# A change to a kernel

A Trainium2 kernel in raw Bass. Each change is traced through the code before it is run; then its result is given, and at the end why.

## The inputs

From the reference program:

~~~python
D_MODEL = 1024
BATCH = 1
SEQ = 256
DEPTH = 1
SSM_EXPAND = 2
SSM_D_INNER = SSM_EXPAND * D_MODEL
SSM_HEAD_DIM = 64
SSM_HEADS = SSM_D_INNER // SSM_HEAD_DIM
SSM_GROUPS = 4
SSM_STATE = 128
SSM_CONV = 4
SSM_CHUNK = 128
SSM_CONV_DIM = SSM_D_INNER + 2 * SSM_GROUPS * SSM_STATE
ATT_HEADS = 16
ATT_HEAD_DIM = 64
ATT_WIDTH = ATT_HEADS * ATT_HEAD_DIM
IDX_HEADS = 8
IDX_HEAD_DIM = 64
TOPK_MAX = 256
Q_BLOCK = 128
NEG_INF = -1e30
MEM_LEN = 256
X_HEADS = 4
X_HEAD_DIM = D_MODEL // X_HEADS
MOE_GROUPS = 4
MOE_EXPERTS_PER_GROUP = 8
MOE_EXPERTS = MOE_GROUPS * MOE_EXPERTS_PER_GROUP
MOE_TOPK = 2
MOE_HIDDEN = 512
EPS = 1e-6
IN_SPLIT_SIZES = (SSM_D_INNER, SSM_CONV_DIM, SSM_HEADS,
                  ATT_WIDTH, ATT_HEAD_DIM, ATT_HEAD_DIM,
                  IDX_HEADS * IDX_HEAD_DIM, IDX_HEAD_DIM, IDX_HEADS,
                  D_MODEL, D_MODEL)
D_IN_PROJ = sum(IN_SPLIT_SIZES)
kernel_name = "hybrid_ssd_dsa_hmoe_block"
~~~

The reference program's inputs, by name, type and shape:

~~~text
x: float32 [1, 256, 1024]
mem: float32 [1, 256, 1024]
norm_mix: float32 [1, 1024]
w_in: float32 [1, 1024, 8936]
conv_w: float32 [1, 3072, 4]
conv_b: float32 [1, 3072]
dt_bias: float32 [1, 32]
a_log: float32 [1, 32]
d_skip: float32 [1, 32]
ssm_norm: float32 [1, 2048]
w_ssm_out: float32 [1, 2048, 1024]
w_att_out: float32 [1, 1024, 1024]
w_mix_out: float32 [1, 1024, 1024]
norm_x: float32 [1, 1024]
norm_mem: float32 [1, 1024]
w_xq: float32 [1, 1024, 1024]
w_xkv: float32 [1, 1024, 2048]
w_xo: float32 [1, 1024, 1024]
norm_moe: float32 [1, 1024]
w_rg: float32 [1, 1024, 4]
b_rg: float32 [1, 4]
w_re: float32 [1, 1024, 32]
b_re: float32 [1, 32]
w_e_gate: float32 [1, 32, 1024, 512]
w_e_up: float32 [1, 32, 1024, 512]
w_e_down: float32 [1, 32, 512, 1024]
norm_final: float32 [1024]
~~~

## The kernel

This version passes the check below. Parts that the changes do not touch are left out, as marked.

~~~python
import concourse.bass as bass
from concourse import mybir
from contextlib import ExitStack
F32 = mybir.dt.float32
F32R = mybir.dt.float32r
I32 = mybir.dt.int32
ACT = mybir.ActivationFunctionType
ALU = mybir.AluOpType
AXX = mybir.AxisListType.X
P = 128
SEQ, D = 256, 1024
NT = SEQ // P
KT = D // P
EPS = 1e-6
D_INNER, N_STATE, N_GROUPS, SSM_HEADS, HEAD = 2048, 128, 4, 32, 64
# ... lines 16 to 18 left out
EXPERTS, GROUPS, PER_GROUP, HID = 32, 4, 8, 512
CAP = 64
PAIRS = EXPERTS // 2
MAX_PASSES = SEQ // CAP
# ... lines 23 to 28 left out
MOE_SLOTS = 8
# ... lines 30 to 32 left out
def hybrid_block(nc, x, mem, norm_mix, w_in, conv_w, conv_b, dt_bias, a_log, d_skip, ssm_norm,
# ... lines 34 to 36 left out
    with ctx:
        def sb(name, shape, dt=F32):
            return ctx.enter_context(nc.sbuf_tensor(name, shape, dt))
        def sem(name):
            return ctx.enter_context(nc.semaphore(name))
# ... lines 42 to 48 stand in the diff
            at[region] = base + total
            total += kb * KB
        ctx.enter_context(nc.sbuf_tensor("arena", [P, (total + 64) // 4], F32))
        def place(name, shape, region, dt=F32, skip=0):
            return nc.alloc_sbuf_tensor_at(name, shape, dt, offset=at[region] + skip)
        raw_w = place("raw_w", [P, RING, UNIT], "raw")
        lo_w = place("lo_w", [P, RING, UNIT], "raw", F32R)
        hi_w = place("hi_w", [P, HI_RING, UNIT], "hi", F32R)
        zs = place("zs", [P, 16, SEQ], "zs")
        y_hi = place("y_hi", [P, 16, SEQ], "zs", F32R)
        gates = place("gates", [P, 16, SEQ], "gates")
        xdt = place("xdt", [P, NT, D_INNER], "xdt")
        ysT = place("ysT", [P, 16, SEQ], "ys")
        y_lo = place("y_lo", [P, 16, SEQ], "ys", F32R)
        bc = place("bc", [P, 8, SEQ], "bc")
        a_hi = place("a_hi", [P, 8, SEQ], "bc", F32R)
        qT = place("qT", [P, 8, SEQ], "q")
        a_lo = place("a_lo", [P, 8, SEQ], "q", F32R)
        xres = place("xres", [P, NT, D], "x")
        u_lo = place("u_lo", [P, KT, SEQ], "x", F32R)
        u_hi = place("u_hi", [P, KT, SEQ], "u", F32R)
        outb = place("outb", [P, NT, D], "ys")
        def two_halves(name, *places):
            return [place(f"{name}_{h}", [P, 2048], region, skip=kb * KB) for h, (region, kb) in enumerate(places)]
        moe_slot = [two_halves("gate_a", ("zs", 0), ("zs", 8)), two_halves("gate_b", ("gates", 0), ("gates", 8)),
                    two_halves("up_a", ("xdt", 0), ("xdt", 8)), two_halves("up_b", ("raw", 24), ("raw", 32)),
# ... lines 75 to 89 stand in the diff
        tri = sb("tri", [P, P])
        ones = sb("ones", [P, P])
        iota64 = sb("iota64", [P, CAP])
        prm = sb("prm", [P, 448])
        wr = sb("wr", [P, KT, 36])
        st = sb("st", [P, 480])
        flat_xdt = xdt[:, :, :].rearrange("p a b -> p (a b)")
        flat_ys = ysT[:, :, :].rearrange("p a b -> p (a b)")
        flat_work = work[:, :, :].rearrange("p a b -> p (a b)")
        flat_qi = qiT[:, :, :].rearrange("p a b -> p (a b)")
# ... lines 100 to 102 left out
        kxT = flat_xdt[:, 0:2048].rearrange("p (k t) -> p k t", k=KT)
        vx = memn
        xn1 = flat_ys[:, 2048:4096].rearrange("p (i d) -> p i d", i=NT)
        qxT = flat_ys[:, 0:2048].rearrange("p (k t) -> p k t", k=KT)
        xn2 = xn1
        tT = qxT
        raw = flat_work[:, 0:3 * 260].rearrange("p (n w) -> p n w", n=3)
        cacc = flat_work[:, 780:780 + 512].rearrange("p (n w) -> p n w", n=2)
        rel = flat_work[:, 1536:1536 + 1536].rearrange("p (n w) -> p n w", n=2)
        prob = work[:, 0:4, :]
        probT = work[:, 4:6, :]
        albi = flat_qi[:, 0:768].rearrange("p (h w) -> p h w", h=2)
        seg = work[:, 0:4, :]
        mdec = work[:, 4:8, :]
        ysq = flat_work[:, 3072:3072 + 512].rearrange("p (n w) -> p n w", n=2)
        pX = flat_work[:, 0:2048].rearrange("p (n w) -> p n w", n=4)
        pXT = flat_work[:, 2048:3072].rearrange("p (n w) -> p n w", n=2)
        tr_tmp = flat_work[:, 3584:4608].rearrange("p (n w) -> p n w", n=2)
        mix_tmp = flat_work[:, 512:1024].rearrange("p (n w) -> p n w", n=2)
        rs_bc = flat_work[:, 0:256]
# ... lines 123 to 125 left out
        g_mix, g_mem, g_x, g_moe = (prm[:, 136 + 8 * i:144 + 8 * i] for i in range(4))
# ... lines 127 to 133 left out
        dA = prm[:, 384:448].rearrange("p (i h) -> p i h", i=NT)
        flat_cb = cbm[:, :, :].rearrange("p a b -> p (a b)")
        cwrow = flat_cb[0:24, 0:512]
        prow = flat_cb[0:40, 768:896]
# ... lines 138 to 154 stand in the diff
        bank = [ctx.enter_context(nc.psum_tensor(f"bank{i}", [P, 512], F32)) for i in range(8)]
        acc_bank = [[bank[0], bank[1]], [bank[6], bank[7]]]
        landed = [sem(f"landed{s}") for s in range(RING)]
        moe_landed = [[sem(f"moe_landed{s}_{h}") for h in range(2)] for s in range(MOE_SLOTS)]
        hi_done = sem("hi_done")
        lo_done = sem("lo_done")
# ... lines 161 to 176 left out
        xn_ready = sem("xn_ready")
# ... lines 178 to 203 left out
        gn_ms, gn_rstd = sem("gn_ms"), sem("gn_rstd")
        xs_ready, xmx_ready, xexp_done, xpn_ready, xpt_ready, xpt_evac, xo_ready, xo_evac = (
            sem(n) for n in ("xs_ready", "xmx_ready", "xexp_done", "xpn_ready", "xpt_ready", "xpt_evac",
                             "xo_ready", "xo_evac"))
# ... lines 208 to 215 stand in the diff
            sem(n) for n in ("moe_done", "f_ssq", "f_ms", "f_rstd", "f_out", "stored"))
        GATE, UP, DOWN = (0, 6), 2, 4
        steps = (["k", "ki", "tm0", "tm1"] + [f"qi{b}" for b in range(4)] + [f"bc{b}" for b in range(8)]
# ... lines 219 to 223 left out
        STEP = {s: n for n, s in enumerate(steps)}
# ... lines 225 to 231 left out
        def cols(w, c0, n):
            return w[0, :, c0:c0 + n].rearrange("(p t) n -> p t n", t=KT)
        def rows(w, half, c0):
            return w[0, 512 * half:512 * half + 512, c0:c0 + 512].rearrange("(t p) n -> p t n", p=P)
        units, LAST_STEP = [("kk", None, KT), ("tm", None, KT)], {"kk": "ki", "tm": "tm1"}
        for kind, w, c0, n in (("qi", w_in, C_QI, 2), ("bc", w_in, C_B, 4), ("xs", w_in, C_XS, 8), ("q", w_in, C_Q, 4),
# ... lines 238 to 240 left out
            for j in range(n):
# ... lines 242 to 251 left out
                else:
                    units.append((f"{kind}{j}", cols(w, c0 + 256 * j, 256), KT))
# ... lines 254 to 257 left out
        UN = {u[0]: n for n, u in enumerate(units)}
        PIECES = [[(0, C_K, HEAD), (HEAD, C_K, HEAD), (2 * HEAD, C_KI, HEAD), (3 * HEAD, C_KI, HEAD)],
                  [(SM_V, C_V, HEAD), (SM_WI, C_WI, IDX_HEADS), (SM_DT, C_DT, SSM_HEADS)]]
        def unit_len(n):
            return KT * TM_W if n == UN["tm"] else UNIT
# ... lines 263 to 283 left out
        def _(sp):
            def load_half(s, e, w, h):
                t = HID * D // P // w.shape[3]
                src = w[0:1, bass.ds(e, 1), :, :].rearrange("o e (p t) n -> p (o e t) n", p=P)
                sp.dma_start(moe_slot[s][h][:, :].rearrange("p (t n) -> p t n", t=t // 2),
                             src[:, t // 2 * h:t // 2 * h + t // 2, :])\
                    .then_inc(moe_landed[s][h], 16)
# ... lines 291 to 293 left out
            small_dmas = [(prow[0:24, :], conv_b[0, :].rearrange("(b p) -> b p", p=P)),
# ... lines 295 to 297 left out
                          (dtb, dt_bias[0:1, :].to_broadcast([P, SSM_HEADS])),
                          (alog, a_log[0:1, :].to_broadcast([P, SSM_HEADS])),
                          (g_mem, norm_mem[0, :].rearrange("(p t) -> p t", t=KT)),
                          (g_x, norm_x[0, :].rearrange("(p t) -> p t", t=KT)),
                          (g_moe, norm_moe[0, :].rearrange("(p t) -> p t", t=KT)),
# ... lines 303 to 309 left out
            sp.dma_start(g_mix, norm_mix[0, :].rearrange("(p t) -> p t", t=KT)).then_inc(gmix_in, 16)
# ... lines 311 to 333 left out
            def load_two(kind, pair, w, used, turns):
                for h in range(2):
                    sp.wait_ge(used, 2 * turns - 1 + h)
# ... lines 337 to 384 left out
        def _(pool):
# ... lines 386 to 437 left out
            for m in LOW_ON_POOL:
                pool.wait_ge(hi_done, m + 1)
                nc.gpsimd.tensor_tensor(lo_w[:, m % RING, :], raw_w[:, m % RING, :],
                                        hi_w[:, m % HI_RING, :].bitcast(F32), ALU.subtract).then_inc(lo_pool, 1)
# ... lines 442 to 455 left out
            pool.wait_ge(cb_done, N_GROUPS)
            pool.wait_ge(prm_ready, 2)
            for b in range(SSM_HEADS // 2):
                for a in range(2):
# ... lines 460 to 465 left out
                    nc.gpsimd.tensor_tensor(mdec[:, 2 * ((b + 1) % 2) + a, :], seg[:, 2 * (b % 2) + a, :],
                                            cbm[:, h // 8, :], ALU.mult).then_inc(m_ready, 1)
# ... lines 468 to 471 left out
        def _(act):
# ... lines 473 to 526 left out
            def evac(name, dst, scale=1.0, src=None):
# ... lines 528 to 532 left out
                nc.scalar.activation(dst, src, ACT.Copy, scale=scale).then_inc(evac_act, 1)
# ... lines 534 to 541 left out
            for name, d in (("k", kz), ("ki", kiz)):
# ... lines 543 to 545 left out
                nc.scalar.activation(d[64:128, 1, :], bank[n % 2][64:128, 0:SEQ], ACT.Copy).then_inc(evac_act, 1)
# ... lines 547 to 565 left out
            def conv_out(n):
                act.wait_ge(conv_done, n + 1)
                dst = bc[:, n, :] if n < 8 else ysT[:, n - 8, :]
                nc.scalar.activation(dst, cacc[:, n % 2, :], ACT.Silu).then_inc(conv_silu, 1)
# ... lines 570 to 590 left out
            def values_hi(b):
                act.wait_ge(pv_ready, b + 1)
                nc.scalar.activation(a_hi[:, b, :], bank[6 + b % 2][:, 0:SEQ], ACT.Copy).then_inc(pv_evac, 1)
# ... lines 594 to 614 left out
            def gated_hi(b):
                act.wait_ge(yg_ready, b + 1)
                nc.scalar.activation(y_hi[:, b, :], ysT[:, b, :], ACT.Copy, scale=sgain[:, b:b + 1])\
# ... lines 618 to 629 left out
            nc.scalar.activation(zs[:, :, :], zs[:, :, :], ACT.Silu).then_inc(zsilu, 1)
# ... lines 631 to 653 left out
            for b in range(8):
                split_hi_through(UN[f"so{b}"] + 2)
                if b >= 1:
                    act.wait_ge(mix_ready, b)
                    nc.scalar.activation(a_hi[:, b - 1, :], mix_tmp[:, (b - 1) % 2, :], ACT.Copy).then_inc(mix_hi, 1)
            act.wait_ge(mix_ready, 8)
            nc.scalar.activation(a_hi[:, 7, :], mix_tmp[:, 1, :], ACT.Copy).then_inc(mix_hi, 1)
# ... lines 661 to 673 left out
            for h in range(X_HEADS):
# ... lines 675 to 682 left out
                if h >= 1:
                    for c in range(2):
                        act.wait_ge(xo_ready, 2 * (h - 1) + c + 1)
                        nc.scalar.activation(a_hi[:, 2 * (h - 1) + c, :], bank[6 + c][:, 0:SEQ], ACT.Copy)\
                            .then_inc(xo_evac, 1)
            for c in range(2):
                act.wait_ge(xo_ready, 2 * (X_HEADS - 1) + c + 1)
                nc.scalar.activation(a_hi[:, 2 * (X_HEADS - 1) + c, :], bank[6 + c][:, 0:SEQ], ACT.Copy)\
# ... lines 691 to 696 stand in the diff
            nc.scalar.activation(rt[:, 96:98], rt[:, 96:98], ACT.Exp).then_inc(rexp_done, 1)
# ... lines 698 to 710 stand in the diff
                for c in range(2):
                    last = nc.scalar.activation(junk[:, 2 * i + c, :], acc_bank[i][c][:, :], ACT.Square,
                                                accum_out=st[:, 128 + 2 * i + c:129 + 2 * i + c])
                last.then_inc(f_ssq, 1)
# ... lines 715 to 718 left out
        def _(dve):
# ... lines 720 to 724 left out
            tt, ts_, stt = nc.vector.tensor_tensor, nc.vector.tensor_scalar, nc.vector.scalar_tensor_tensor
            group, split, split_groups = [0], [0], [0]
            def split_lo_through(n):
                while split[0] <= min(n, len(units) - 1):
# ... lines 729 to 734 left out
                    tt(lo_w[:, m % RING, 0:w], raw_w[:, m % RING, 0:w], hi_w[:, m % HI_RING, 0:w].bitcast(F32),
                       ALU.subtract).then_inc(lo_done, 1)
# ... lines 737 to 740 left out
            def norm_rows(n, src, dst):
# ... lines 742 to 746 left out
                for i in range(NT):
                    ts_(dst[:, i, :], src[:, i, :], st[:, c + 2 + i:c + 3 + i], None, ALU.mult).then_inc(xn_ready, 1)
            def columns_of(i, gain, hiT, loT, tiles=1):
                def low(i, q, g):
                    dve.wait_ge(tr_hi, g + 1)
                    blk = (slice(None), slice(4 * q, 4 * q + 4), slice(P * i, P * i + P))
                    tt(loT[blk], tr_tmp[:, g % 2, :].rearrange("p (k t) -> p k t", k=4), hiT[blk].bitcast(F32),
                       ALU.subtract).then_inc(tr_evac, 1)
                before = None
                for ii in range(i, i + tiles):
                    for q in range(2):
# ... lines 758 to 761 left out
                        ps = bank[2 + g % 2][:, :].rearrange("p (k t) -> p k t", k=4)
                        gb = gain[:, 4 * q:4 * q + 4].unsqueeze(2).to_broadcast([P, 4, P])
                        tt(tr_tmp[:, g % 2, :].rearrange("p (k t) -> p k t", k=4), ps, gb, ALU.mult)\
                            .then_inc(tr_gain, 1)
                        if before is not None:
# ... lines 767 to 770 left out
            def columns_f32(i, gain, dstT):
                for q in range(2):
                    g = group[0]
                    dve.wait_ge(tr_ready, g + 1)
                    tt(dstT[:, 4 * q:4 * q + 4, P * i:P * i + P],
                       bank[2 + g % 2][:, :].rearrange("p (k t) -> p k t", k=4),
                       gain[:, 4 * q:4 * q + 4].unsqueeze(2).to_broadcast([P, 4, P]), ALU.mult).then_inc(tr_evac, 1)
# ... lines 778 to 792 left out
            hb = dtb.unsqueeze(1).to_broadcast([P, NT, SSM_HEADS])
            link(tt(r, small_tm[:, :, SM_DT - SM_V:SM_DT - SM_V + SSM_HEADS], hb, ALU.add))
            link(ts_(dt, r, 0.0, None, ALU.max))
            stt(e1, dt, -2.0, r, ALU.mult, ALU.add).then_inc(dt_exp_in, 1)
# ... lines 797 to 829 left out
            def topk_round(i):
                lo, hi = ((0, 128), (128, 384))[i]
# ... lines 832 to 835 left out
            def cb_out(g):
                dve.wait_ge(cb_ready, g + 1)
                ps = bank[4 + g % 2]
                tt(cbm[:, g, 0:128], ps[:, 0:128], tri[:, :], ALU.mult)
                nc.vector.tensor_copy(cbm[:, g, 128:256], ps[:, 128:256])
                tt(cbm[:, g, 256:384], ps[:, 256:384], tri[:, :], ALU.mult).then_inc(cb_done, 1)
# ... lines 842 to 849 left out
            for n in range(24):
# ... lines 851 to 860 left out
                stt(cbuf, rb[:, 0:256], cw[:, 0, ch:ch + 1], cbuf, ALU.mult, ALU.add).then_inc(conv_done, 1)
# ... lines 862 to 867 left out
            for j in range(4):
# ... lines 869 to 872 left out
                if j == 1:
                    link(ts_(selm[:, :], isc[:, :], TAKEN, -1.0, ALU.is_equal, ALU.add))
                    stt(selm[:, :], selm[:, :], -NEG, caus[:, :], ALU.mult, ALU.add).then_inc(mask_ready, 1)
# ... lines 876 to 963 left out
            def att_gate(b):
# ... lines 965 to 968 left out
                tt(gates[:, 8 + b, :], bank[n % 2][:, 0:SEQ], gates[:, 8 + b, :], ALU.mult).then_inc(evac_dve, 1)
            for b in range(8):
                att_gate(b)
                if b == 1:
                    dve.wait_ge(ssq_mm, 16)
                    link(ts_(rs_bc, bank[2][:, 0:SEQ], 1.0 / D_INNER, EPS, ALU.mult, ALU.add))
# ... lines 975 to 983 left out
            for b in range(8):
# ... lines 985 to 993 left out
                tt(m, bank[n % 2][:, 0:SEQ], gates[:, b, :], ALU.mult).then_inc(evac_dve, 1)
# ... lines 995 to 997 left out
                tt(a_lo[:, b, :], m, a_hi[:, b, :].bitcast(F32), ALU.subtract).then_inc(mix_lo, 1)
            def residual_and_norm(prefix, nn, dst, between=None):
                split_lo_through(UN[f"{prefix}00"] + 2)
                for c in range(2):
                    for i in range(NT):
# ... lines 1003 to 1007 left out
                        if between is not None and c == 1 and i == 1:
                            between()
                        if c == 1:
# ... lines 1011 to 1015 left out
                            ts_(dst[:, i, :], xres[:, i, :], r, None, ALU.mult).then_inc(xn_ready, 1)
# ... lines 1017 to 1025 left out
            def cross_lo(h):
                for c in range(2):
                    b = 2 * h + c
                    dve.wait_ge(xo_evac, b + 1)
                    tt(a_lo[:, b, :], bank[6 + c][:, 0:SEQ], a_hi[:, b, :].bitcast(F32), ALU.subtract)\
# ... lines 1031 to 1046 left out
                nc.vector.tensor_copy(pXT[:, 0, 0:256], bank[2][:, 0:256])
                nc.vector.tensor_copy(pXT[:, 1, 0:256], bank[2][:, 256:512]).then_inc(xpt_evac, 1)
                if h >= 1:
                    cross_lo(h - 1)
# ... lines 1051 to 1063 stand in the diff
            glog = L[:, :, 0:4]
            gmx = rt[:, 72:74]
            ge = rt[:, 80:88].rearrange("p (i n) -> p i n", i=NT)
            dexp = rt[:, 96:98]
# ... lines 1068 to 1076 left out
            def over(v, n):
                return v.unsqueeze(2).to_broadcast([P, NT, n])
            def first_max(dst, src, rev, n, vmax):
                link(nc.vector.tensor_reduce(out=vmax, in_=src, axis=AXX, op=ALU.max))
                link(tt(dst, src, over(vmax, n), ALU.is_equal))
                link(tt(dst, dst, rev.unsqueeze(1).to_broadcast([P, NT, n]), ALU.mult))
# ... lines 1083 to 1085 left out
            tt(ge, glog, over(gmx, GROUPS), ALU.subtract).then_inc(rexp_in, 1)
            link(ts_(oh2[:, :, 0:4], oh_g, -1.0, -NEG, ALU.add, ALU.mult))
            link(tt(em.rearrange("p i (g e) -> p i g e", g=GROUPS),
                    L[:, :, 4:36].rearrange("p i (g e) -> p i g e", g=GROUPS),
                    oh2[:, :, 0:4].unsqueeze(3).to_broadcast([P, NT, GROUPS, PER_GROUP]), ALU.add))
            first_max(oh1, em, rev32, EXPERTS, v1)
            link(stt(em, oh1, 3 * NEG, em, ALU.mult, ALU.add))
            first_max(oh2, em, rev32, EXPERTS, v2)
            tt(dexp, v2, v1, ALU.subtract).then_inc(rexp_in, 1)
# ... lines 1095 to 1100 left out
            link(nc.vector.reciprocal(tmp2, tmp2))
            link(tt(v1, pg, tmp2, ALU.mult))
            link(tt(v2, v1, dexp, ALU.mult))
            link(tt(oh1, oh1, over(v1, EXPERTS), ALU.mult))
# ... lines 1105 to 1111 stand in the diff
            dve.wait_ge(rpos, 1)
            link(tt(pm, bank[5][:, 0:64].rearrange("p (i n) -> p i n", i=NT), msk, ALU.mult))
            link(ts_(pos_all[:, :, 0:EXPERTS], pm, -1.0, None, ALU.add))
            select(0)
            for k in range(1, MAX_PASSES):
                ts_(pos_all[:, :, EXPERTS * k:EXPERTS * k + EXPERTS], pm, -1.0 - CAP * k, None, ALU.add)
            link(nc.vector.tensor_reduce(out=rt[:, 500:501], in_=bank[5][:, 64:96], axis=AXX, op=ALU.max))
            link(ts_(rt[:, 501:502], rt[:, 500:501], CAP + 0.5, 1.0, ALU.is_gt, ALU.add))
            for k in range(2, MAX_PASSES):
                link(stt(rt[:, 501:502], rt[:, 500:501], CAP * k + 0.5, rt[:, 501:502], ALU.is_gt, ALU.add))
            ts_(n_it[:, 0:1], rt[:, 501:502], float(PAIRS), None, ALU.mult)
# ... lines 1123 to 1154 stand in the diff
                    .then_inc(f_ms, 1)
            dve.wait_ge(gainf_in, 16)
            for i in range(NT):
                dve.wait_ge(f_rstd, i + 1)
                for c in range(2):
                    last = stt(outb[:, i, 512 * c:512 * c + 512], acc_bank[i][c][:, :], st[:, 136 + i:137 + i],
# ... lines 1161 to 1163 left out
        def _(pe):
            mm, tp = nc.tensor.matmul, nc.tensor.transpose
# ... lines 1166 to 1169 left out
            def product(dst, left, right, first, last):
                mm(dst, left[0], right[0], start=first, stop=False)
                mm(dst, left[0], right[1], start=False, stop=False)
                return mm(dst, left[1], right[0], start=False, stop=last)
            u_parts, m_parts, a_parts, y_parts = (u_hi, u_lo), (u_hi, m_lo), (a_hi, a_lo), (y_hi, y_lo)
            def transposes_of(xn, i, split=True):
                pe.wait_ge(xn_ready, group[0] // 2 + 1)
                for q in range(2):
# ... lines 1178 to 1180 left out
                    for k in range(4):
                        last = tp(bank[2 + g % 2][:, P * k:P * k + P], xn[:, i, 4 * q + k::KT], ident[:, :])
# ... lines 1183 to 1192 left out
            def fm_step(name, w, c0, act_parts, nk=KT):
                b = bank_of(name)
                for k in range(nk):
                    last = product(b[:, 0:SEQ], [x[:, k, c0:c0 + P] for x in w], [x[:, k, :] for x in act_parts],
                                   k == 0, k == nk - 1)
                last.then_inc(proj_ready, 1)
            def tm_steps(prefix, c, act_parts, sem=None, halves=None):
                banks = {}
                for half in range(2):
                    w = use_unit(f"{prefix}{c}{half}")
                    if sem is not None:
# ... lines 1204 to 1220 left out
            for i in range(NT):
                b = bank_of(f"tm{i}")
                for k in range(KT):
                    last = product(b[:, 0:TM_W], [x[:, k, P * i:P * i + P] for x in u_parts],
                                   [x[:, k, :] for x in w], k == 0, k == KT - 1)
                last.then_inc(proj_ready, 1)
            pe.wait_ge(prm_in, 16 * N_PRM)
            for k in range(CONV_K):
                tp(bank[4][:, 24 * k:24 * k + 24], cwrow[:, k::CONV_K], ident[0:24, 0:24])
            tp(bank[4][:, 96:136], prow[:, :], ident[0:40, 0:40])
            mm(bank[5][:, 0:16], sel2[:, :], drow[:, :], start=True, stop=True).then_inc(prm_tr, 1)
            def indexer(b):
# ... lines 1233 to 1237 left out
                mm(bank[4][:, 0:256].rearrange("p (a s) -> p a s", a=2), qiT[:, b, 0:P], kiz[:, :, 0:P],
                   start=True, stop=True)
                mm(bank[5][:, :].rearrange("p (a s) -> p a s", a=2), qiT[:, b, P:SEQ], kiz[:, :, :],
# ... lines 1241 to 1253 left out
            for b in range(16):
# ... lines 1255 to 1257 left out
                if b == 3:
# ... lines 1259 to 1261 left out
                    mm(bank[6][:, 64:96], ones[:, :], dA[:, 0, :], start=True, stop=True).then_inc(acs_ready, 1)
# ... lines 1263 to 1282 left out
            def scores(b):
                wait_evac(pe, f"q{b}")
                if b == 0:
                    pe.wait_ge(cb_done, N_GROUPS)
# ... lines 1287 to 1397 left out
            def x_scores(h):
                for i in range(NT):
# ... lines 1400 to 1403 left out
                    for c in range(2):
                        last = mm(bank[4 + i][:, 0:256], qxT[:, 2 * h + c, P * i:P * i + P], kxT[:, 2 * h + c, :],
# ... lines 1406 to 1408 left out
            for h in range(X_HEADS):
# ... lines 1410 to 1414 left out
                for m in range(2):
                    for i in range(NT):
                        last = tp(bank[2][:, 256 * m + P * i:256 * m + P * i + P],
                                  pX[:, 2 * (h % 2) + i, P * m:P * m + P], ident[:, :])
                last.then_inc(xpt_ready, 1)
                pe.wait_ge(xpt_evac, h + 1)
                for c in range(2):
# ... lines 1422 to 1425 left out
                    for m in range(2):
                        f0 = 256 * h + P * c
                        last = mm(bank[6 + c][:, 0:SEQ], vx[:, m, f0:f0 + P], pXT[:, m, 0:256],
# ... lines 1429 to 1433 left out
            for i in range(NT):
                transposes_of(xn2, i, split=False)
                pe.wait_ge(tr_evac, 14 + 2 * i)
                for k in range(KT):
                    last = mm(bank[4][:, 36 * i:36 * i + 36], tT[:, k, P * i:P * i + P], wr[:, k, :],
                              start=(k == 0), stop=(k == KT - 1))
            last.then_inc(rl_ready, 1)
            wait_evac(pe, "xo11")
            def residual_sum(i, c):
                return mm(acc_bank[i][c][:, :], ident[:, :], xres[:, i, 512 * c:512 * c + 512], start=True,
                          stop=False, skip_group_check=True)
# ... lines 1445 to 1448 left out
            mm(bank[5][:, 0:32], tri[:, :], m_t[:, 0, :], start=True, stop=True)
            mm(bank[5][:, 32:64], ones[:, :], m_t[:, 0, :], start=True, stop=False)
            mm(bank[5][:, 32:64], tri[:, :], m_t[:, 1, :], start=False, stop=True)
# ... lines 1452 to 1463 stand in the diff
                        pe.wait_ge(moe_landed[slot + a][h], 16 * turns)
                    for k in range(KT // 2 * h, KT // 2 * h + KT // 2):
                        for a in range(2):
                            w = moe_slot[slot + a][h][:, :].rearrange("p (t n) -> p t n", t=KT // 2)
# ... lines 1468 to 1486 stand in the diff
                                w = moe_slot[DOWN + a][h][:, :].rearrange("p (t n) -> p t n", t=2)
# ... lines 1488 to 1528 stand in the diff
_OUTS = [((1, 256, 1024), "float32")]
def kernel(**inputs):
    import numpy as _np
# ... lines 1532 to 1540 left out
    for i, (shape, dtype) in enumerate(_OUTS):
# ... lines 1542 to 1546 left out
~~~

## The check

Each version is built for the chip and then run in the instruction-level simulator with its race detector on. The run must end, and the outputs must be finite and agree with the reference within bounds. A version can fail by a data race, a semaphore race, a deadlock, NaN or inf, wrong values, a read of memory that it has not written, or a refusal by the build. The simulator fills memory that was never written with NaN and refuses most reads of bytes that still belong to an earlier tile.

## Change 1, to the kernel above

~~~diff
--- before.py
+++ after.py
@@ -42,7 +42,7 @@
         ctx.enter_context(nc.allow_non_contiguous_dma(reason="a few small parameter vectors"))
         KB = 1024
         sizes = (("raw", 40), ("hi", 24), ("zs", 16), ("gates", 16), ("xdt", 16), ("ys", 16), ("bc", 8), ("q", 8),
-                 ("x", 8), ("u", 8), ("work", 18))
+                 ("x", 8), ("u", 8), ("work", 18), ("misc", 20))
         base = (nc.sbuf_base + 63) // 64 * 64
         at, total = {}, 0
         for region, kb in sizes:
@@ -75,15 +75,16 @@
                     two_halves("down_a", ("raw", 0), ("raw", 8)), two_halves("down_b", ("hi", 16), ("raw", 16)),
                     two_halves("gate_c", ("bc", 0), ("q", 0)), two_halves("gate_d", ("x", 0), ("u", 0))]
         moe_buf = place("moe_buf", [P, 4096], "hi")
-        cbm = sb("cbm", [P, N_GROUPS, 384])
-        qiT = sb("qiT", [P, 4, SEQ])
-        kz = sb("kz", [P, 2, SEQ])
-        kiz = sb("kiz", [P, 2, SEQ])
+        qiT = place("qiT", [P, 4, SEQ], "misc")
+        kz = place("kz", [P, 2, SEQ], "misc", skip=4 * KB)
+        kiz = place("kiz", [P, 2, SEQ], "misc", skip=6 * KB)
+        isc, selm, dist, caus = (place(n, [P, 384], "misc", skip=8 * KB + 1536 * i)
+                                 for i, n in enumerate(("isc", "selm", "dist", "caus")))
+        cbm = place("cbm", [P, N_GROUPS, 384], "misc", skip=14 * KB)
+        xn_hi = place("xn_hi", [P, NT, KT, P], "misc", F32R)
+        xn_lo = place("xn_lo", [P, NT, KT, P], "misc", F32R, skip=8 * KB)
+        comb_all = place("comb_all", [P, NT, MAX_PASSES * EXPERTS], "misc", skip=16 * KB)
         small_tm = sb("small_tm", [P, NT, TM_W])
-        isc = sb("isc", [P, 384])
-        selm = sb("selm", [P, 384])
-        dist = sb("dist", [P, 384])
-        caus = sb("caus", [P, 384])
         work = place("work", [P, 12, 384], "work")
         m_lo = place("m_lo", [P, KT, SEQ], "work", F32R, skip=6 * KB)
         ident = sb("ident", [P, P])
@@ -138,17 +139,17 @@
         sel2 = sb("sel2", [2, P])
         drow = sb("drow", [2, 16])
         n_it = sb("n_it", [P, 3], I32)
-        pos_all = sb("pos_all", [P, NT, MAX_PASSES * EXPERTS + 2])
-        comb_all = flat_cb[:, 0:NT * (MAX_PASSES * EXPERTS + 2)].rearrange("p (i n) -> p i n", i=NT)
+        pos_all = sb("pos_all", [P, NT, MAX_PASSES * EXPERTS + 4])
         bias3 = pos_all[:, 0, 0:96].rearrange("p (k h) -> p k h", k=3)
-        xg = moe_buf[:, 0:1024].rearrange("p (k j) -> p k j", k=KT)
-        yj = moe_buf[:, 1024:2048]
+        xg = place("xg", [P, KT, 4 * CAP], "ys", skip=8 * KB)
+        y_pair_hi = place("y_pair_hi", [P, 2, 512], "hi", F32R)
+        y_pair_lo = place("y_pair_lo", [P, 2, 512], "hi", F32R, skip=4 * KB)
         hs = moe_buf[:, 2048:2560]
         hh = moe_buf[:, 2560:3072]
         hT = moe_buf[:, 3072:3584].rearrange("p (k j) -> p k j", k=4)
-        S = flat_work[:, 0:256].rearrange("p (i a j) -> p i a j", i=NT, a=2)
-        Sw = flat_work[:, 256:512].rearrange("p (i a j) -> p i a j", i=NT, a=2)
-        SwT = flat_work[:, 512:768].rearrange("p (i t) -> p i t", i=NT)
+        slot_w = moe_buf[:, 3584:3586]
+        S = place("S", [P, NT, 4, CAP], "work", F32R)
+        ST = [place(f"ST{o}", [P, NT, P], "work", F32R, skip=(2 + o) * KB) for o in range(2)]
         gain_f = flat_work[:, 1024:2048]
         junk = moe_buf[:, 0:2048].rearrange("p (n w) -> p n w", n=4)
         rt = flat_work[:, 3072:4096]
@@ -208,8 +209,10 @@
         rl_ready, rexp_in, rexp_done, rmask, rpos = (
             sem(n) for n in ("rl_ready", "rexp_in", "rexp_done", "rmask", "rpos"))
         route_ready = sem("route_ready")
-        m_sel, m_gath, m_xg, m_silu, m_h, m_tr, m_ht, m_st, m_y0, m_y1, m_sw = (
-            sem("moe_" + n) for n in ("sel", "gathered", "xg", "silu", "h", "transposed", "hT", "swT", "y_act", "y_dve", "sw"))
+        m_sel, m_gath, m_xg, m_silu, m_h, m_tr, m_ht, m_ts, m_st, m_yhi, m_ylo, m_sc = (
+            sem("moe_" + n) for n in ("selected", "gathered", "xg", "silu", "h", "transposed", "hT", "slots_turned", "slots_out",
+                                      "y_hi", "y_lo", "scattered"))
+        xn_hi_done, xn_lo_done = sem("xn_hi_done"), sem("xn_lo_done")
         gate_used, up_used, down_used = sem("gate_used"), sem("up_used"), sem("down_used")
         residual_in = sem("residual_in")
         moe_done, f_ssq, f_ms, f_rstd, f_out, stored = (
@@ -691,6 +694,10 @@
                     .then_inc(xo_evac, 1)
             split_hi_through(UN["xo00"] + 2)
             norm_stats_by_tile("xo", 3, xn2)
+            for i in range(NT):
+                act.wait_ge(xn_ready, 7 + i)
+                nc.scalar.activation(xn_hi[:, i, :, :], xn2[:, i, :].rearrange("p (c k) -> p k c", k=KT), ACT.Copy)\
+                    .then_inc(xn_hi_done, 1)
             act.wait_ge(rexp_in, 1)
             nc.scalar.activation(rt[:, 80:88], rt[:, 80:88], ACT.Exp).then_inc(rexp_done, 1)
             act.wait_ge(rexp_in, 2)
@@ -698,13 +705,19 @@
             act.wait_ge(xpt_ready, X_HEADS)
             act.dma_start(gain_f, norm_final.rearrange("(o d) -> o d", o=1).to_broadcast([P, D]))\
                 .then_inc(gainf_in, 16)
+            def silu_and_y_hi(n, gates_seen):
+                act.wait_ge(gate_used, gates_seen)
+                nc.scalar.activation(hs, bank[4][:, :], ACT.Silu).then_inc(m_silu, 1)
+                act.wait_ge(down_used, 2 * n + 2)
+                for c in range(2):
+                    nc.scalar.activation(y_pair_hi[:, c, :], bank[2 + c][:, :], ACT.Copy).then_inc(m_yhi, 1)
+            silu_and_y_hi(0, 2)
+            silu_and_y_hi(1, 4)
             act.wait_ge(route_ready, 1)
-            n_iter = act.value_load(n_it[0:1, 0:1], min_val=PAIRS, max_val=PAIRS * MAX_PASSES)
-            with act.Fori(0, n_iter) as i:
-                act.wait_ge(up_used, 2 * i + 2)
-                nc.scalar.activation(hs, bank[4][:, :], ACT.Silu).then_inc(m_silu, 1)
-                act.wait_ge(down_used, 2 * i + 2)
-                nc.scalar.activation(yj[:, 0:512], bank[2][:, :], ACT.Copy).then_inc(m_y0, 1)
+            n_twice = act.value_load(n_it[0:1, 2:3], min_val=PAIRS // 2, max_val=PAIRS // 2 * MAX_PASSES)
+            with act.Fori(1, n_twice) as j:
+                for o in range(2):
+                    silu_and_y_hi(2 * j + o, 4 * j + 2 * o + 2)
             warm_sqrt()
             for i in range(NT):
                 act.wait_ge(moe_done, i + 1)
@@ -1051,13 +1064,19 @@
             cross_lo(X_HEADS - 1)
             residual_and_norm("xo", 3, xn2, lambda: columns_f32(0, g_moe, tT))
             columns_f32(1, g_moe, tT)
-            iota_b = iota64[:, :].unsqueeze(1).to_broadcast([P, 2, CAP])
-            def select(col):
+            iota_b = iota64[:, :].unsqueeze(1).to_broadcast([P, 4, CAP])
+            def select(turn):
                 for i in range(NT):
-                    pc = pos_all[:, i, bass.ds(col, 2)].unsqueeze(2).to_broadcast([P, 2, CAP])
+                    pc = pos_all[:, i, bass.ds(4 * turn, 4)].unsqueeze(2).to_broadcast([P, 4, CAP])
                     last = tt(S[:, i, :, :], iota_b, pc, ALU.is_equal)
                 last.then_inc(m_sel, 1)
+            def rows_lo(i):
+                dve.wait_ge(xn_hi_done, i + 1)
+                tt(xn_lo[:, i, :, :], xn2[:, i, :].rearrange("p (c k) -> p k c", k=KT), xn_hi[:, i, :, :].bitcast(F32),
+                   ALU.subtract).then_inc(xn_lo_done, 1)
             L = rt[:, 0:72].rearrange("p (i n) -> p i n", i=NT)
+            for i in range(NT):
+                rows_lo(i)
             dve.wait_ge(rl_ready, 1)
             link(tt(L, bank[4][:, 0:72].rearrange("p (i n) -> p i n", i=NT),
                     brt.unsqueeze(1).to_broadcast([P, NT, 36]), ALU.add))
@@ -1105,7 +1124,6 @@
             link(tt(oh2, oh2, over(v2, EXPERTS), ALU.mult))
             link(tt(cmb, oh1, oh2, ALU.add))
             nc.vector.memset(pos_all[:, :, MAX_PASSES * EXPERTS:], -1000.0)
-            nc.vector.memset(comb_all[:, :, MAX_PASSES * EXPERTS:], 0.0)
             for k in range(MAX_PASSES):
                 last = nc.vector.tensor_copy(comb_all[:, :, EXPERTS * k:EXPERTS * k + EXPERTS], cmb)
             link(last)
@@ -1123,32 +1141,43 @@
             ts_(n_it[:, 2:3], rt[:, 501:502], float(PAIRS // 2), None, ALU.mult)
             nc.vector.tensor_copy(n_it[:, 1:2], rt[:, 501:502]).then_inc(route_ready, 1)
             dve.wait_ge(route_ready, 1)
-            def gathered_out(n):
-                dve.wait_ge(m_gath, n)
-                for q in range(2):
-                    gb = g_moe[:, 4 * q:4 * q + 4].unsqueeze(2).to_broadcast([P, 4, P])
-                    last = tt(xg[:, 4 * q:4 * q + 4, :], bank[2 + q][:, :].rearrange("p (k j) -> p k j", k=4), gb,
-                              ALU.mult)
-                last.then_inc(m_xg, 1)
-            n_iter = dve.value_load(n_it[0:1, 0:1], min_val=PAIRS, max_val=PAIRS * MAX_PASSES)
-            gathered_out(1)
-            with dve.Fori(0, n_iter) as it:
-                dve.wait_ge(m_sel, it + 1)
-                for i in range(NT):
-                    cc = comb_all[:, i, bass.ds(2 * it, 2)].unsqueeze(2).to_broadcast([P, 2, CAP])
-                    last = tt(Sw[:, i, :, :], S[:, i, :, :], cc, ALU.mult)
-                last.then_inc(m_sw, 1)
-                dve.wait_ge(m_sw, it + 1)
-                select(2 * it + 2)
-                dve.wait_ge(m_silu, it + 1)
-                tt(hh, hs, bank[5][:, :], ALU.mult).then_inc(m_h, 1)
-                gathered_out(it + 2)
-                dve.wait_ge(m_tr, it + 1)
+            def gathered_out(turn):
+                for q in range(4):
+                    dve.wait_ge(m_gath, 4 * turn + q + 1)
+                    gb = g_moe[:, 2 * q:2 * q + 2].unsqueeze(2).to_broadcast([P, 2, 4 * CAP])
+                    tt(xg[:, 2 * q:2 * q + 2, :], bank[2 + q % 2][:, :].rearrange("p (k j) -> p k j", k=2), gb,
+                       ALU.mult).then_inc(m_xg, 1)
+            def slots_out(n, o, scattered=None):
+                dve.wait_ge(m_ts, n + 1)
+                if scattered is not None:
+                    dve.wait_ge(m_sc, scattered)
+                nc.vector.tensor_copy(ST[o][:, :, :], bank[2][:, 0:256].rearrange("p (i t) -> p i t", i=NT))
+                for a in range(2):
+                    last = nc.vector.tensor_copy(slot_w[64 * a:64 * a + 64, o:o + 1], bank[2][64 * a:64 * a + 64, 256 + a:257 + a])
+                last.then_inc(m_st, 1)
+            def pair_of_experts(n, o, turn, scattered):
+                slots_out(n, o, scattered)
+                if o == 1:
+                    select(turn + 1)
+                dve.wait_ge(m_st, n + 1)
+                dve.wait_ge(m_silu, n + 1)
+                dve.wait_ge(up_used, 2 * n + 2)
+                stt(hh, hs, slot_w[:, o:o + 1], bank[5][:, :], ALU.mult, ALU.mult).then_inc(m_h, 1)
+                dve.wait_ge(m_tr, n + 1)
                 nc.vector.tensor_copy(hT[:, :, :], bank[4][:, :].rearrange("p (k j) -> p k j", k=4)).then_inc(m_ht, 1)
-                nc.vector.tensor_copy(SwT[:, :, :], bank[5][:, 0:256].rearrange("p (i t) -> p i t", i=NT))\
-                    .then_inc(m_st, 1)
-                dve.wait_ge(down_used, 2 * it + 2)
-                nc.vector.tensor_copy(yj[:, 512:1024], bank[3][:, :]).then_inc(m_y1, 1)
+                if o == 1:
+                    gathered_out(turn + 1)
+                for c in range(2):
+                    dve.wait_ge(down_used, 2 * n + 2)
+                    dve.wait_ge(m_yhi, 2 * n + 1 + c)
+                    tt(y_pair_lo[:, c, :], bank[2 + c][:, :], y_pair_hi[:, c, :].bitcast(F32), ALU.subtract).then_inc(m_ylo, 1)
+            gathered_out(0)
+            pair_of_experts(0, 0, 0, None)
+            pair_of_experts(1, 1, 0, None)
+            n_twice = dve.value_load(n_it[0:1, 2:3], min_val=PAIRS // 2, max_val=PAIRS // 2 * MAX_PASSES)
+            with dve.Fori(1, n_twice) as j:
+                for o in range(2):
+                    pair_of_experts(2 * j + o, o, j, 2 * j + o - 1)
             for i in range(NT):
                 dve.wait_ge(f_ssq, i + 1)
                 inverse_mean(st[:, 136 + i:137 + i], st[:, 128 + 2 * i:129 + 2 * i], st[:, 129 + 2 * i:130 + 2 * i])\
@@ -1452,12 +1481,17 @@
             mm(bank[5][:, 64:96], ones[:, :], m_t[:, 0, :], start=True, stop=False)
             mm(bank[5][:, 64:96], ones[:, :], m_t[:, 1, :], start=False, stop=True).then_inc(rpos, 1)
             residual_sum(1, 1).then_inc(residual_in, 1)
-            def gather():
-                for k in range(KT):
-                    for i in range(NT):
-                        last = mm(bank[2 + k // 4][:, P * (k % 4):P * (k % 4) + P], xn2[:, i, k::KT],
-                                  S[:, i, :, :], start=(i == 0), stop=(i == NT - 1))
-                last.then_inc(m_gath, 1)
+            def gather(turn):
+                pe.wait_ge(m_sel, turn + 1)
+                for q in range(4):
+                    if q >= 2:
+                        pe.wait_ge(m_xg, 4 * turn + q - 1)
+                    for k in (2 * q, 2 * q + 1):
+                        for i in range(NT):
+                            for part in (xn_hi, xn_lo):
+                                last = mm(bank[2 + q % 2][:, 256 * (k % 2):256 * (k % 2) + 256], part[:, i, k, :], S[:, i, :, :],
+                                          start=(i == 0 and part is xn_hi), stop=(i == NT - 1 and part is xn_lo))
+                    last.then_inc(m_gath, 1)
             def first_layer(ps, slot, turns, used):
                 for h in range(2):
                     for a in range(2):
@@ -1468,19 +1502,24 @@
                             last = mm(ps[64 * a:64 * a + 64, :], xg[:, k, CAP * a:CAP * a + CAP],
                                       w[:, k % (KT // 2), :], start=(k == 0), stop=(k == KT - 1))
                     last.then_inc(used, 1)
-            def transposes_and_down(it):
-                pe.wait_ge(m_h, it + 1)
-                for k in range(4):
-                    tp(bank[4][:, P * k:P * k + P], hh[:, k::4], ident[:, :])
-                pe.wait_ge(m_sw, it + 1)
+            def slots_turned(n, o):
                 for i in range(NT):
-                    last = tp(bank[5][:, P * i:P * i + P], Sw[:, i, :, :], ident[:, :])
-                last.then_inc(m_tr, 1)
-                pe.wait_ge(m_xg, it + 2)
-                pe.wait_ge(m_ht, it + 1)
+                    tp(bank[2][:, P * i:P * i + P], S[:, i, 2 * o:2 * o + 2, :].bitcast(F32), ident[:, :])
+                for i in range(NT):
+                    last = mm(bank[2][:, 256:258], S[:, i, 2 * o:2 * o + 2, :].bitcast(F32), comb_all[:, i, bass.ds(2 * n, 2)],
+                              start=(i == 0), stop=(i == NT - 1))
+                last.then_inc(m_ts, 1)
+            def scatter(o, i, done):
+                for c in range(2):
+                    for y in (y_pair_hi, y_pair_lo):
+                        last = mm(acc_bank[i][c][:, :], ST[o][:, i, :], y[:, c, :], start=False, stop=False,
+                                  skip_group_check=True)
+                if done is not None:
+                    last.then_inc(done, 1)
+            def second_layer(n):
                 for h in range(2):
                     for a in range(2):
-                        pe.wait_ge(moe_landed[DOWN + a][h], 16 * it + 16)
+                        pe.wait_ge(moe_landed[DOWN + a][h], 16 * n + 16)
                     for c in range(2):
                         for k in (2 * h, 2 * h + 1):
                             for a in range(2):
@@ -1488,41 +1527,45 @@
                                 last = mm(bank[2 + c][64 * a:64 * a + 64, :], hT[:, k, CAP * a:CAP * a + CAP],
                                           w[:, k % 2, 512 * c:512 * c + 512], start=(k == 0), stop=(k == 3))
                     last.then_inc(down_used, 1)
-            def scatter(n, done=None):
-                pe.wait_ge(m_y0, n)
-                pe.wait_ge(m_y1, n)
-                pe.wait_ge(m_st, n)
-                for i in range(NT):
-                    for c in range(2):
-                        last = mm(acc_bank[i][c][:, :], SwT[:, i, :], yj[:, 512 * c:512 * c + 512],
-                                  start=False, stop=False, skip_group_check=True)
-                    if done is not None:
-                        last.then_inc(done, 1)
-            def pair_of_experts(it, j, odd):
-                pe.wait_ge(m_st, it)
-                pe.wait_ge(m_xg, it + 1)
-                first_layer(bank[4], GATE[odd], j + 1, gate_used)
-                scatter(it)
-                first_layer(bank[5], UP, it + 1, up_used)
-                pe.wait_ge(m_sel, it + 2)
-                gather()
-                transposes_and_down(it)
-            pe.wait_ge(m_sel, 1)
-            gather()
-            pe.wait_ge(m_xg, 1)
-            first_layer(bank[4], GATE[0], 1, gate_used)
-            first_layer(bank[5], UP, 1, up_used)
-            pe.wait_ge(m_sel, 2)
-            gather()
-            transposes_and_down(0)
-            pair_of_experts(1, 0, 1)
+            def pair_of_experts(n, o, turn, first=False):
+                if not first:
+                    pe.wait_ge(m_ht, n)
+                if o == 0:
+                    pe.wait_ge(m_xg, 4 * turn + 4)
+                first_layer(bank[4], GATE[o], turn + 1, gate_used)
+                if not first:
+                    pe.wait_ge(m_yhi, 2 * n)
+                    pe.wait_ge(m_ylo, 2 * n)
+                slots_turned(n, o)
+                first_layer(bank[5], UP, n + 1, up_used)
+                if not first:
+                    scatter(1 - o, 0, None)
+                pe.wait_ge(m_h, n + 1)
+                for k in range(4):
+                    last = tp(bank[4][:, P * k:P * k + P], hh[:, k::4], ident[:, :])
+                last.then_inc(m_tr, 1)
+                if not first:
+                    scatter(1 - o, 1, m_sc)
+                pe.wait_ge(m_st, n + 1)
+                if o == 1:
+                    gather(turn + 1)
+                    pe.wait_ge(m_xg, 4 * turn + 8)
+                pe.wait_ge(m_ht, n + 1)
+                second_layer(n)
+            pe.wait_ge(xn_lo_done, NT)
+            gather(0)
+            pair_of_experts(0, 0, 0, True)
+            pair_of_experts(1, 1, 0)
             pe.wait_ge(route_ready, 1)
             n_iter = pe.value_load(n_it[0:1, 0:1], min_val=PAIRS, max_val=PAIRS * MAX_PASSES)
             n_twice = pe.value_load(n_it[0:1, 2:3], min_val=PAIRS // 2, max_val=PAIRS // 2 * MAX_PASSES)
             with pe.Fori(1, n_twice) as j:
-                for odd in range(2):
-                    pair_of_experts(2 * j + odd, j, odd)
-            scatter(n_iter, moe_done)
+                for o in range(2):
+                    pair_of_experts(2 * j + o, o, j)
+            pe.wait_ge(m_yhi, 2 * n_iter)
+            pe.wait_ge(m_ylo, 2 * n_iter)
+            for i in range(NT):
+                scatter(1, i, moe_done)
 _INS = ["x", "mem", "norm_mix", "w_in", "conv_w", "conv_b", "dt_bias", "a_log", "d_skip", "ssm_norm",
         "w_ssm_out", "w_att_out", "w_mix_out", "norm_x", "norm_mem", "w_xq", "w_xkv", "w_xo", "norm_moe",
         "w_rg", "b_rg", "w_re", "b_re", "w_e_gate", "w_e_up", "w_e_down", "norm_final"]
~~~

### Trace

1. Hunks in order.
- `sizes` gains `("misc", 20)`. `qiT`, `kz`, `kiz`, `isc`, `selm`, `dist`, `caus` and `cbm` move there, overlaid by new `xn_hi`, `xn_lo` and `comb_all`.
- `pos_all` grows to 132 columns. `xg` goes to `ys` +8 KB as [P,8,256]. `y_pair_hi` and `y_pair_lo` go to `hi` +0 and +4 KB. `slot_w`, a four-expert `S` and two `ST` buffers replace `Sw` and `SwT`.
- Semaphores: `m_ts`, `m_yhi`, `m_ylo`, `m_sc`, `xn_hi_done`, `xn_lo_done` arrive; `m_y0`, `m_y1`, `m_sw` go.
- ACT: copies to `xn_hi`; `silu_and_y_hi` twice peeled, then a loop.
- DVE: `select(turn)`, `rows_lo`, `gathered_out`, `slots_out`, `pair_of_experts`; a memset of `comb_all` padding is dropped.
- PE: `gather(turn)` over banks 2 and 3, `slots_turned`, `scatter`, `second_layer`, the pair body, the tail.

2. Space. The old separate buffers were 6 + 4 + 2 + 2 + 6 = 20 KB, and `misc` is 20 KB. `pos_all` adds 2·2·4 = 16 bytes. No meaningful growth.

3. Misc overlay. `xn_hi` is 2·8·128·4 = 8 KB at 0, `xn_lo` covers 8–16 KB, and `comb_all` 16–17 KB. They are disjoint. The old tenants belong to the indexer, attention and SSM phases, before `xn_ready` reaches 7. `prow` lies at 17 KB, beyond `comb_all`.

4. Is `xg` safe over `xn2`? `xn2` is `flat_ys[:, 2048:4096]`, the same `ys` 8–16 KB. `gather` now reads `xn_hi` and `xn_lo`. `rows_lo` waits `xn_hi_done`, so ACT's reads are over, and the PE transposes are covered by `tr_ready`. `gathered_out(0)` writes only after `m_gath`, which follows `pe.wait_ge(xn_lo_done, NT)`. That closes.

5. Operands. The gather multiplies F32R by F32R; the slot transpose and the `comb_all` product bitcast `S` to F32 against F32 operands. The scatter is F32R on both sides with N = 512, one bank. All PE inputs are SBUF and all outputs PSUM. `stt(hh, hs, slot_w, bank[5])` has one PSUM tensor input. No refusal appears.

6. Bounds. With 32·4 = 128 columns, the last turn is 31 at most, and `select(32)` reads 128..131 of 132, filled by the memset at -1000. `comb_all` is read at 2n, 2n+1 with n at most 63, so up to 127. The dropped padding is not needed.

7. Counts. Pair 0: PE waits `m_xg` 4, which `gathered_out(0)` supplies. ACT waits `gate_used` 2, then `down_used` 2. Pair 1: PE waits `m_ht` 1, then `m_yhi` 2 and `m_ylo` 2, given by pair 0. `gather(1)` needs `m_sel` 2 from `select(1)`, issued by DVE right after `slots_out(1)`; its q=2 waits `m_xg` 5, the first copy of turn 1. Then PE waits `m_xg` 8 and `m_ht` 2. Pair 2 (j=1): ACT waits `gate_used` 4+0+2 = 6, and DVE waits `m_sc` 1, given in pair 1 by the scatter of pair 0. The last pair n_iter-1 leaves `m_yhi` at 2·n_iter, matching the tail. No cycle.

8. Banks 2 and 3. `slots_turned` writes bank 2 after `m_yhi` and `m_ylo` of the previous pair. `second_layer` and the next gather follow `m_st`, so DVE's `slots_out` has left bank 2; in odd pairs `second_layer` also follows `m_xg` 4·turn+8, so `gathered_out` has left it too. DVE's read of bank 2 for `y_pair_lo` starts after `m_yhi` 2n+1, while ACT has moved to bank 3. Its bank 3 read waits 2n+2. No collision here. Bank 4 is rewritten after `m_ht`, bank 5 after `m_h`.

9. `ST[o]` at pair n is rewritten after `m_sc` n-1, the scatter of pair n-2, the last user of that parity. `S` is rewritten by `select(turn + 1)` after `m_ts` of the odd pair, whose wait also covers earlier gathers because matmuls complete in program order. `y_pair_hi` at pair n is rewritten after `down_used` 2n+2, which PE reaches after both scatters of n-1. In the loop, these buffers close.

10. Does each pair read its own gathered rows? `xg` has 256 columns, four experts of 64, since `gather` streams all of `S[:, i, :, :]`. `first_layer` keeps `xg[:, k, CAP * a:CAP * a + CAP]` with a in 0, 1. It takes no `o` or column offset; for n = 1 it is called with GATE[1] = slot 6 and still reads columns 0..127. Experts 2 and 3 are thus applied to rows gathered for experts 0 and 1, while `slots_turned(1, 1)` builds scatter positions from `S[:, i, 2:4, :]`. Rows of one pair land on tokens of another. That is finite but wrong on every odd pair.

11. The tail of `hi`. Is `y_pair_hi` free when ACT starts the final squares? `junk` is still `moe_buf[:, 0:2048]` as four blocks of 512. ACT runs `act.wait_ge(moe_done, i + 1)` and then writes `junk[:, 2 * i + c, :]`. For i = 0 this is floats 0..1023, bytes 0–4095 of `hi`. `y_pair_hi` is [P,2,512] at `hi` +0, exactly those bytes.

12. PE's tail: `scatter(1, 0, moe_done)` attaches the first increment to its fourth matmul. `scatter(1, 1, moe_done)` follows with no wait, reading `y_pair_hi[:, 0, :]` and then `y_pair_hi[:, 1, :]`. ACT passes at `moe_done` 1 and overwrites `junk[:, 0, :]` while PE streams those bytes. The only ordering signal for the second scatter is `moe_done` 2, which ACT awaits only for i = 1. Before the change, `yj` sat at floats 1024..2047, touched only by i = 1's junk, and so was covered by `moe_done` 2; the new placement loses that. The accumulator banks themselves differ (0/1 read, 6/7 written), so this is an SBUF write against a read.

13. The Trainium skill's architecture overview says engines run independently unless a semaphore orders them and calls unsynchronised access to one memory a real hazard. Nothing orders this pair on any schedule, and four 512-column matmuls leave ample time for overlap.

14. Ranking. Both faults are certain. The wrong slice in step 10 starts earlier, but it is finite and visible only when outputs are compared. The unordered overwrite of `y_pair_hi` is met by the race detector during the run, before that comparison. The forecast is a data race at the tail, with wrong values standing behind it.

Verdict before the run: it fails with a data race (chance of passing: 2 in 100).

### Result

The version failed with a data race.

~~~text
RaceCondition: Single-core race (core 0)
WRITE(moe_buf_82) without proper synchronization with prior op READ(y_pair_hi_97) which is PE instruction #4719, but this WRITE is only synchronized with PE instructions through #4718.
Prior Instruction I-7722 :  PE Matmult out=[dt.float32@bank6_set:[[512, 128], [1, 512]]] in=[dt.float32r@y_pair_hi_97_set:[[1024, 128], [1, 512]], dt.float32r@ST1_101_set+128:[[256, 128], [1, 128]]] start_tensor_calc=False stop_tensor_calc=False tile_size=(128, 128) tile_position=(0, 0) 
Current Instruction I-1880 : ACT Activation wait:S[moe_done]>=1 out=[dt.float32@moe_buf_82_set:[[4096, 128], [1, 512]], dt.float32@st_set+128:[[480, 128], [1, 1]]] in=[dt.float32@bank0_set:[[512, 128], [1, 512]], 0, 1, 0] func=ActivationFunctionType.Square 
~~~

## Trying a fix

Steps 11 and 12 found it: `junk` is the message's `moe_buf_82`, its WRITE passing at `moe_done` 1, and #4719 is an unordered read of `y_pair_hi_97` with `ST1`. Awaiting `moe_done` NT supplies the order without new placement. Step 10's wrong `xg` columns are mended too.

~~~diff
--- before.py
+++ after.py
@@ -721,5 +721,5 @@
             warm_sqrt()
             for i in range(NT):
-                act.wait_ge(moe_done, i + 1)
+                act.wait_ge(moe_done, NT)
                 for c in range(2):
                     last = nc.scalar.activation(junk[:, 2 * i + c, :], acc_bank[i][c][:, :], ACT.Square,
@@ -1493,5 +1493,5 @@
                                           start=(i == 0 and part is xn_hi), stop=(i == NT - 1 and part is xn_lo))
                     last.then_inc(m_gath, 1)
-            def first_layer(ps, slot, turns, used):
+            def first_layer(ps, slot, turns, used, o):
                 for h in range(2):
                     for a in range(2):
@@ -1500,5 +1500,5 @@
                         for a in range(2):
                             w = moe_slot[slot + a][h][:, :].rearrange("p (t n) -> p t n", t=KT // 2)
-                            last = mm(ps[64 * a:64 * a + 64, :], xg[:, k, CAP * a:CAP * a + CAP],
+                            last = mm(ps[64 * a:64 * a + 64, :], xg[:, k, CAP * (2 * o + a):CAP * (2 * o + a + 1)],
                                       w[:, k % (KT // 2), :], start=(k == 0), stop=(k == KT - 1))
                     last.then_inc(used, 1)
@@ -1533,10 +1533,10 @@
                 if o == 0:
                     pe.wait_ge(m_xg, 4 * turn + 4)
-                first_layer(bank[4], GATE[o], turn + 1, gate_used)
+                first_layer(bank[4], GATE[o], turn + 1, gate_used, o)
                 if not first:
                     pe.wait_ge(m_yhi, 2 * n)
                     pe.wait_ge(m_ylo, 2 * n)
                 slots_turned(n, o)
-                first_layer(bank[5], UP, n + 1, up_used)
+                first_layer(bank[5], UP, n + 1, up_used, o)
                 if not first:
                     scatter(1 - o, 0, None)
~~~

The tail raises `moe_done` exactly NT times, the last on the final scatter matmul, so ACT's first square follows every read of both `y_pair` buffers and no deadlock arises. With `o`, odd pairs read columns 128 to 255 of the 256 in `xg`, matching their slots and weights. No space or count changes. A value fault that the race hid remains the main risk, since the outputs have not yet been compared; a pass is likely. Chance of passing: 88 in 100.

The patched version passed the check.

The run confirms that the fault reported and step 10's slip are both gone; it does not show that the column offset alone turns wrong values right, and the patched version was not run on a chip. Waiting for `moe_done` NT cures the race. It gives up the overlap of tile 0's squares with `scatter(1, 1, moe_done)`, which `junk` on bytes no late matmul reads would have kept.

## Why change 1 failed

The rule: a write that reuses bytes another engine reads must be ordered, through semaphores, after the last earlier read of those bytes, and an increment on one matmul vouches for that matmul and those before it, not for the next. The first half is the architecture overview's, in the Trainium skill, and the second follows from the TensorE page's program order. Before the change tile 0's squares overwrote no scatter operand. A chip could scatter squares in place of expert outputs; whether ACT would overtake PE is not run.

The trace in hindsight. The forecast was right, and steps 11 and 12 decided it; both hold. Step 10's second fault, `xg` read without an `o` offset, is plain from the code, and no run shows it alone; the patched version mends it with `CAP * (2 * o + a)`. Step 4's "covered by `tr_ready`" and step 3's phase order rested partly on left-out lines. Step 13's "ample time for overlap" is an estimate, not run.

To carry over. When a buffer moves onto bytes shared with a scratch view used after the loop, compare its byte range with each scratch block, and check that the semaphore value awaited before each block that overlaps it covers the last read of the shared bytes and not only the first of the final reads.
